# A change to a kernel

A Trainium2 kernel in raw Bass. Each change is traced through the code before it is run; then its result is given, and at the end why.

## The inputs

From the reference program:

~~~python
D_MODEL = 1024
BATCH = 1
SEQ = 128
DEPTH = 2
DEC_BATCH = 1
DEC_SEQ = 256
PAST_LEN = 128
GRID_W = 64
D_CONV = D_MODEL // 4
D_HYENA = D_MODEL // 4
D_ATTN = D_MODEL - D_CONV - D_HYENA
DIFF_DK = 64
N_HEADS = D_ATTN // (2 * DIFF_DK)
DIFF_DV = 2 * DIFF_DK
IN_COLS = 2 * D_CONV + 3 * D_HYENA + 3 * D_ATTN
CONV_WIDTH = 31
SHORT_WIDTH = 3
HYENA_ORDER = 2
HYENA_EMB = 17
HYENA_BANDS = (HYENA_EMB - 1) // 2
HYENA_HIDDEN = 64
HYENA_MIN_DECAY = math.log(1e-2) / 1.5
HYENA_MAX_DECAY = math.log(1e-2) / 0.3
N_EXPERTS = 64
TOP_K = 8
N_GROUPS = 8
TOPK_GROUPS = 4
GROUP_SCORE_TOP = 2
D_EXPERT = 256
D_SHARED = 256
ROUTED_SCALE = 2.5
EXPERT_BLOCK = 128
Q_BLOCK = 128
ROPE_BASE = 10000.0
EPS = 1e-6
N_MOD = 6
kernel_name = 'diff_hymba_flow_step'
~~~

The reference program's inputs, by name, type and shape:

~~~text
x_prompt: float32 [1, 128, 1024]
x_sample: float32 [1, 256, 1024]
cache_k: float32 [1, 2, 4, 128, 128]
cache_v: float32 [1, 2, 4, 128, 128]
c: float32 [1, 1024]
c_ctx: float32 [1024]
w_mod: float32 [2, 1024, 6144]
b_mod: float32 [2, 6144]
g_pre_mix: float32 [2, 1024]
g_post_mix: float32 [2, 1024]
g_pre_ffn: float32 [2, 1024]
g_post_ffn: float32 [2, 1024]
w_in: float32 [2, 1024, 2816]
w_out: float32 [2, 1024, 1024]
conv_w: float32 [2, 31, 256]
conv_b: float32 [2, 256]
conv_ln_g: float32 [2, 256]
conv_ln_b: float32 [2, 256]
hy_short_w: float32 [2, 3, 768]
hy_short_b: float32 [2, 768]
hy_w1: float32 [2, 17, 64]
hy_b1: float32 [2, 64]
hy_w2: float32 [2, 64, 64]
hy_b2: float32 [2, 64]
hy_freq: float32 [2, 64]
hy_w3: float32 [2, 64, 1024]
hy_bias: float32 [2, 2, 256]
lam_q1: float32 [2, 64]
lam_k1: float32 [2, 64]
lam_q2: float32 [2, 64]
lam_k2: float32 [2, 64]
subln_g: float32 [2, 128]
router_w: float32 [2, 1024, 64]
router_b: float32 [2, 64]
exp_w_gate: float32 [2, 64, 1024, 256]
exp_w_up: float32 [2, 64, 1024, 256]
exp_w_down: float32 [2, 64, 256, 1024]
sh_w_gate: float32 [2, 1024, 256]
sh_w_up: float32 [2, 1024, 256]
sh_w_down: float32 [2, 256, 1024]
~~~

## The kernel

This version passes the check below. Parts that the changes do not touch are left out, as marked.

~~~python
import math
from contextlib import ExitStack
import concourse.bass as bass
from concourse import mybir
F32 = mybir.dt.float32
F32R = mybir.dt.float32r
ALU = mybir.AluOpType
ACT = mybir.ActivationFunctionType
AX = mybir.AxisListType.X
P = 128
DM = 1024
KD = DM // P
DEPTH = 2
NT = 3
TOK = NT * P
# ... lines 16 to 23 left out
NE = 64
DE = 256
# ... lines 26 to 31 left out
NPC = 6
BIG = 1.0e30
REPL = -3.0e38
# ... lines 35 to 63 left out
    def do(self, ins, sem):
        self.sig(ins, sem)
        self.wait(sem)
def build(nc, I, O):
    lam_init = [0.8 - 0.6 * math.exp(-0.3 * l) for l in range(DEPTH)]
    with ExitStack() as ctx:
        def sb(name, shape, dt=F32, c=ctx):
            return c.enter_context(nc.sbuf_tensor(name, shape, dt))
        X = sb("X", [P, NT, DM])
        with ExitStack() as ht:
            HT = sb("HT", [P, KD, TOK], c=ht)
        YH = sb("YH", [P, DM], F32R)
        YL = sb("YL", [P, DM], F32R)
        SCAT = sb("SCAT", [P, 2, TOK], F32R)
        sb("unused", [P, KD * TOK - 2 * DM - 2 * TOK])
        RING = sb("RING", [P, SLOTS * CHW])
        GROW = sb("GROW", [P, 2, DM])
# ... lines 81 to 88 left out
        SCR = sb("SCR", [P, 1088])
        RSM = sb("RSM", [P, 200])
        NRD = sb("NRD", [P, 1], mybir.dt.int32)
        IDX = sb("IDX", [P, 2], mybir.dt.int32)
        h_rows = nc.dram_tensor("h_rows", [TOK, DM], F32, kind="Internal").ap()
        PASSED = sb("PASSED", [1, 32])
        with ExitStack() as mx:
# ... lines 96 to 102 left out
            KS = sb("KS", [P, NT, 2, 2, 256], c=mx)
            QT = sb("QT", [P, NH, TOK], c=mx)
            KT = sb("KT", [P, NH, 512], c=mx)
            VC = sb("VC", [P, NH, P], c=mx)
# ... lines 107 to 113 stand in the diff
            WDH = sb("WDH", [P, 2, 2, 512], F32R, c=me)
            WDL = sb("WDL", [P, 2, 2, 512], F32R, c=me)
            EH = sb("EH", [P, 2, KD, P], F32R, c=me)
            EL = sb("EL", [P, 2, KD, P], F32R, c=me)
            AH = sb("AH", [P, 2, P], F32R, c=me)
            AL = sb("AL", [P, 2, P], F32R, c=me)
            SEL_ = sb("SELT", [P, NT, P], F32R, c=me)
            RHE = sb("RHE", [P, NT, 4], F32R, c=me)
            RH = sb("RH", [P, NT, NE, 2], F32R, c=me)
        RS3 = SCR[:, 0:192].rearrange("p (t e) -> p t e", t=NT)
        SEL = SCR[:, 192:384].rearrange("p (t e) -> p t e", t=NT)
        MAX8 = SCR[:, 384:576].rearrange("p (t g e) -> p t g e", t=NT, g=8)
        WTOK = SCR[:, 576:768].rearrange("p (t e) -> p t e", t=NT)
        SELM = SCR[:, 768:960].rearrange("p (t e) -> p t e", t=NT)
        MSK = SCR[:, 960:1024]
        REP = SCR[:, 1024:1088]
        GSC = RSM[:, 0:24].rearrange("p (t g) -> p t g", t=NT)
        CM1 = RSM[:, 24:88].rearrange("p (i j) -> p i j", i=8)
        CM2 = RSM[:, 88:152].rearrange("p (i j) -> p i j", i=8)
        RNK, PEN, TOP = RSM[:, 152:160], RSM[:, 160:168], RSM[:, 168:176]
        SUM = RSM[:, 176:178]
# ... lines 135 to 142 stand in the diff
            return CST[0:rows, a:b]
        def par(name, rows=P):
            a, b = PAR[name]
            return PR[0:rows, a:b]
        ident = cst("ident")
# ... lines 148 to 171 left out
        def piece(q, b):
            if q < 4:
                ks = slice(2 * q, 2 * q + 2)
# ... lines 175 to 185 left out
        class Mix:
            def __init__(self, l):
# ... lines 188 to 191 left out
                self.pe_piece = sem(f"pe_piece_{l}")
# ... lines 193 to 221 left out
                self.a_y = sem(f"a_y_{l}")
                self.y_ready = sem(f"y_ready_{l}")
                self.sc_done = sem(f"sc_done_{l}")
        mixes = [Mix(l) for l in range(DEPTH)]
        (pe_hid, pe_filt, pe_spec, mod_used, mod_half, pe_mod, pe_grow, pe_hT, pe_u, pe_ztr, pe_zspec, pe_conv, pe_ln, pe_qk,
         pe_S, pe_PT, pe_O, pe_OT, pe_y, pe_rt, pe_tk, pe_pos) = map(sem, (
# ... lines 228 to 234 left out
        (d_cond, d_fr, d_arg, d_filt, d_mod, d_ms, d_xn, d_hT, d_u, d_cv, d_sc, d_rope, d_ln, d_zs, d_gate,
         d_max, d_P, d_oms, d_on, d_yms, d_x, d_rt, d_tk, d_pos, d_res, d_lam) = map(sem, (
# ... lines 237 to 240 left out
        K_FILT, K_MOD, K_AU, K_DU, K_CV, K_SC, K_ROPE, K_LN, K_ZS, K_GATE, K_P, K_RT, K_POS = (
# ... lines 242 to 254 left out
        def _(sp):
# ... lines 256 to 281 left out
            def routed(m, l, e, b, before):
                sp.wait_ge(m.w_split, (NPC - 1) * before)
                sp.wait_ge(m.w_split4, before)
# ... lines 285 to 288 left out
            for l in range(DEPTH):
# ... lines 290 to 308 left out
                for t in range(NT):
                    sp.wait_ge(a_tk, 3 * l + t + 1)
                    sp.wait_ge(d_tk, 3 * l + t + 1)
                    sp.dma_start(h_rows[t * P:(t + 1) * P], HTOK[:, t, :]).then_inc(m.h_out, 16)
                routed(m, l, 1, 0, 1)
                sp.wait_ge(d_pos, K_POS * (l + 1))
# ... lines 315 to 317 left out
                with sp.Fori(0, NE // 2 - 1) as i:
                    routed(m, l, 2 * i + 2, 1, 2 * i + 2)
                    routed(m, l, 2 * i + 3, 0, 2 * i + 3)
                with sp.If(rounds > 1):
                    with sp.Fori(1, rounds) as r:
                        with sp.Fori(0, NE // 2) as i:
                            routed(m, l, 2 * i, 1, r * NE + 2 * i)
                            routed(m, l, 2 * i + 1, 0, r * NE + (2 * i + 1))
                sp.wait_ge(m.w_split, rounds * (NE * (NPC - 1)) + (NPC - 1))
                sp.wait_ge(m.w_split4, rounds * NE + 1)
# ... lines 328 to 336 left out
        def _(pool):
# ... lines 338 to 342 left out
            def mixture_pool(l):
# ... lines 344 to 349 left out
                def split(E, b):
                    after(m.w_round, NPC * E + (NPC + 5))
                    src, high, low = piece(4, b)
                    nc.gpsimd.tensor_tensor(low, src, high.bitcast(F32), ALU.subtract).then_inc(m.w_split4, 1)
                def select(E, e, free=True):
# ... lines 355 to 360 left out
                    for t in range(NT):
                        nc.gpsimd.tensor_scalar(SEL_[:, t, :], cst("iota")[:, 0:P], PCOL[:, t:t + 1], None,
                                                ALU.is_equal).then_inc(m.p_sel, 1)
# ... lines 364 to 369 left out
                def step(E, e, b, prev=True, nxt=True, nxt2=True):
                    if nxt2:
                        select(E + 2, e + 2)
                    if prev:
                        after(m.sc_done, E - 1)
                    after(m.d_list, E + 1)
                    nc.gpsimd.tensor_scalar(SCAT[:, b, :], cst("iota"), LST[:, b, 3:4], None, ALU.is_equal).then_inc(m.p_scat, 1)
                    if nxt2:
                        gather(E + 2, b)
# ... lines 379 to 386 stand in the diff
                    gather(E0, 0, free=not first)
                    select(E0 + 1, 1)
                    gather(E0 + 1, 1, free=not first)
                    split(E0, 1)
                    step(E0, 0, 0, prev=False)
                    step(E0 + 1, 1, 1, prev=False)
                    with pool.Fori(1, NE // 2 - 1) as i:
                        step(2 * i + E0, 2 * i, 0)
                        step(2 * i + (E0 + 1), 2 * i + 1, 1)
# ... lines 396 to 401 stand in the diff
                with pool.If(rounds > 1):
                    with pool.Fori(1, rounds) as r:
                        nc.gpsimd.tensor_scalar(POS, POS, -float(P), None, ALU.add).then_inc(m.p_shift, 1)
                        after(m.p_shift, r)
                        a_round(NE * r, False)
# ... lines 407 to 419 left out
        def _(pe):
# ... lines 421 to 427 left out
            def mod_chunk(l, i):
# ... lines 429 to 433 left out
                sec, part = divmod(i, 2)
                for hf in range(2):
                    if part == 0 and sec > 0:
                        pe.wait_ge(a_mod, 12 * l + 2 * sec - 1 + hf)
                    for c in range(4):
                        mm = nc.tensor.matmul(PS[hf][0:2, :], COND[:, 4 * part + c, :], w[:, c, hf * 512:(hf + 1) * 512],
                                              start=(part == 0 and c == 0), stop=(part == 1 and c == 3))
                    if hf == 0:
                        if part == 1:
                            mm.then_inc(mod_half, 1)
                mm.then_inc(mod_used, 1)
                if part == 0 and sec > 0:
                    mod_columns(l, sec - 1)
            def spectra(l, q):
# ... lines 448 to 451 left out
                for part, f in ((0, FA), (1, FB)):
                    if q == 0:
                        w = cst("cf1" if part == 0 else "sf1")
                        mm = nc.tensor.matmul(PS[b + part][:, :], w, f[:, 0, :], start=True, stop=True)
                    else:
                        w = cst("cf2" if part == 0 else "sf2").rearrange("p (t f) -> p t f", t=2)
                        for t in range(2):
                            mm = nc.tensor.matmul(PS[b + part][:, :], w[:, t, (q - 1) * P:q * P], f[:, 1 + t, :],
                                                  start=(t == 0), stop=(t == 1))
                mm.then_inc(pe_spec, 1)
            def gate_rows(l, r):
                for cond in range(2):
                    if cond == 1:
                        pe.wait_ge(a_grow, 4 * (2 * l + r) + 2)
                    for k in range(KD):
                        mm = nc.tensor.matmul(PS[6 + k // 4][:, (k % 4) * P:(k % 4 + 1) * P],
                                              GC[:, r, k, cond:cond + 1].to_broadcast([P, P]), ident,
# ... lines 469 to 502 left out
            def split_down(m, E, hf):
                if hf == 0:
                    pe.wait_ge(m.w_split4, E + 2)
                else:
                    pe.wait_ge(m.w_split, (NPC - 1) * E + 2 * (NPC - 1))
            def mixture_pe(l):
                m = mixes[l]
                for t in range(NT):
                    pe.wait_ge(m.sh_el, t + 1)
                    if t == 0:
                        pe.wait_ge(a_rt, l + 1)
                    for q in range(4):
# ... lines 515 to 530 stand in the diff
                    mm.then_inc(m.sh_at, 1)
                    pe.wait_ge(m.sh_al, t + 1)
                    if t == 0:
                        pe.wait_ge(a_tk, 3 * (l + 1))
                        pe.wait_ge(d_tk, 3 * (l + 1))
                    for hf in range(2):
# ... lines 537 to 542 stand in the diff
                        pe.wait_ge(m.rows_in[b], n)
                    else:
                        pe.wait_ge(m.a_eh, 2 * E + 1)
                        pe.wait_ge(m.d_el, 2 * E + 1)
                    for c in range(4):
                        k = 4 * h + c
                        mm = nc.tensor.transpose(PS[7][:, c * P:(c + 1) * P], XG[:, b, k * P:(k + 1) * P], ident)
                    mm.then_inc(m.pe_rows, 1)
                def lists(E):
                    pe.wait_ge(m.p_sel, NT * E + NT)
# ... lines 553 to 569 stand in the diff
                        pe.wait_ge(m.w_split, (NPC - 1) * E + (NPC + q))
                        if q == 0 or (q == 2 and not nxt):
                            pe.wait_ge(m.a_eh, 2 * E + (q // 2 + 1))
                            pe.wait_ge(m.d_el, 2 * E + (q // 2 + 1))
# ... lines 574 to 588 stand in the diff
                    else:
                        pe.wait_ge(m.y_ready, 2 * E)
                    if nxt2:
                        lists(E + 2)
                    pe.wait_ge(m.d_act, E + 1)
                    for j in range(2):
# ... lines 595 to 601 stand in the diff
                            pe.wait_ge(m.d_al, E + 1)
# ... lines 603 to 608 stand in the diff
                    lists(E0 + 1)
                    pe.wait_ge(m.d_list, E0 + 2)
                    rows(E0, 0, 0, 16 * half + 16)
                    rows(E0, 1, 0, None)
                    step(E0, 0, 16 * half + 16, prev=False)
                    step(E0 + 1, 1, 16 * half + 32)
                    with pe.Fori(1, NE // 2 - 1) as i:
                        step(2 * i + E0, 0, 16 * i + (16 * half + 16))
# ... lines 617 to 623 stand in the diff
                        a_round(NE * r, NE // 2 * r)
            for l in range(DEPTH):
                pe.wait_ge(const_in, 32)
                pe.wait_ge(par_in, 16 * (l + 1))
# ... lines 628 to 635 left out
                for t in range(NT):
# ... lines 637 to 639 left out
                    for half in range(2):
                        mm = nc.tensor.matmul(PS[b + half][:, :], HID[:, 4, t * P:(t + 1) * P],
                                              par("w3", 64)[:, half * 512:(half + 1) * 512], start=True, stop=True)
# ... lines 643 to 656 left out
                for n in range(10):
# ... lines 658 to 661 left out
                    w = RING[:, (i % SLOTS) * CHW + (n % 4) * DM:(i % SLOTS) * CHW + (n % 4 + 1) * DM].rearrange(
# ... lines 663 to 679 left out
                for c in range(2):
                    mm = nc.tensor.matmul(PS[6][:, 0:TOK], cst("mean"), CN[:, c, :], start=(c == 0), stop=(c == 1))
# ... lines 682 to 694 left out
                    mm = nc.tensor.matmul(PS[6][:, 0:TOK], cst("mean"), SG[:, c, :], start=(c == 0), stop=(c == 1))
# ... lines 696 to 804 left out
        def _(act):
            own = Own(act)
            sc = nc.scalar
            def grow(l, r):
                g = GROW[:, :, :].rearrange("t c (q k) -> t c k q", k=KD)
                for cond in range(2):
                    act.wait_ge(pe_grow, 2 * (2 * l + r) + cond + 1)
                    for b in range(2):
                        own.sig(sc.activation(g[:, cond, 4 * b:4 * b + 4, :],
                                              PS[6 + b][:, :].rearrange("t (k q) -> t k q", k=4), ACT.Copy), a_grow)
            def squares(l, r):
                if l + r > 0:
                    act.wait_ge(d_x, 6 * l + 3 * r)
                for t in range(NT):
                    own.wait(a_ss)
                    own.sig(sc.activation(SCR[:, 0:DM], X[:, t, :], ACT.Square, accum_out=ST[:, t:t + 1]), a_ss)
            def features(l, r):
                for k in range(KD):
                    act.wait_ge(pe_hT, 8 * (2 * l + r) + k + 1)
                    own.sig(sc.activation(HT[:, k, 0:P], PS[4 + k % 2][:, 0:P], ACT.Identity,
                                          bias=MODC[:, 3 * r, k, 0:1], scale=ASC[:, r, k, 0:1]), a_hT)
            def y_squares(l, r, ready):
                for t in range(NT):
                    for hf in range(2):
                        ready(t, hf)
                        own.sig(sc.activation(SCR[:, 0:512], PS[2 * t + hf][:, :], ACT.Square,
                                              accum_out=ST[:, 6 + 2 * t + hf:7 + 2 * t + hf]), a_yss)
                        own.wait(a_yss)
            def mixture_act(l):
# ... lines 834 to 836 left out
                def rnd(q, b):
                    src, high, _ = piece(q, b)
                    sc.activation(high, src, ACT.Copy).then_inc(m.w_round, 1)
                def tokens(t):
                    if t == 2:
                        act.wait_ge(m.sh_gu, 1)
                    sc.activation(EH[:, t % 2, :, :], HT[:, :, t * P:(t + 1) * P], ACT.Copy).then_inc(m.sh_eh, 1)
# ... lines 844 to 848 left out
                for n in range(6):
                    if n % 2 == 0:
                        act.wait_ge(pe_tk, 6 * l + n + 1)
                        own.sig(sc.activation(HTOK[:, n // 2, 0:512], PS[n][:, :], ACT.Copy), a_tk)
                    if n < 4:
                        rnd(2 + n, 0)
# ... lines 855 to 863 stand in the diff
                        tokens(2)
                    act.wait_ge(m.sh_at, t + 1)
                    if t > 0:
                        act.wait_ge(m.sh_dn, t)
                    sc.activation(AH[:, :, :].rearrange("p j s -> p (j s)"), PS[7][:, 0:DE], ACT.Copy).then_inc(m.sh_ah, 1)
                rounds = act.value_load(NRD[0:1, 0:1], min_val=1, max_val=NT)
                def rows(E, h, b):
                    act.wait_ge(m.pe_rows, 2 * E + (h + 1))
                    sc.activation(EH[:, b, 4 * h:4 * h + 4, :].rearrange("p k s -> p (k s)"), PS[7][:, :],
                                  ACT.Copy).then_inc(m.a_eh, 1)
                def step(E, b, raw_n, prev=True, nxt=True):
# ... lines 875 to 895 stand in the diff
                    raws(1, 48 * half + 48)
                    for q in range(NPC):
                        rnd(q, 1)
# ... lines 899 to 905 stand in the diff
                    step(E0 + (NE - 2), 0, 48 * half + (48 * (NE // 2 - 1) + 96))
                    step(E0 + (NE - 1), 1, None, nxt=False)
                    act.wait_ge(m.sc_done, E0 + NE)
                act.wait_ge(m.sh_dn, NT)
                a_round(0, 0)
                with act.If(rounds > 1):
                    with act.Fori(1, rounds) as r:
                        a_round(NE * r, NE // 2 * r)
            act.wait_ge(const_in, 32)
            own.sig(sc.activation(COND[:, :, :].rearrange("p k c -> p (k c)"), cst("cond"), ACT.Sigmoid), a_cond)
            for l in range(DEPTH):
                act.wait_ge(par_in, 16 * (l + 1))
                squares(l, 0)
                for n in range(2):
                    act.wait_ge(d_arg, 8 * l + 4 * (n + 1))
                    own.sig(sc.activation(HID[:, 3 + n, :], HID[:, 2, :], ACT.Sin, scale=2 * math.pi), a_hid)
                act.wait_ge(d_fr, 5 * (l + 1))
                own.sig(sc.activation(ST[:, 34:36], ST[:, 32:34], ACT.Exp), a_lam)
                def mod_rows(sec):
                    for hf in range(2):
# ... lines 926 to 929 left out
                        sc.activation(MROW[:, sec % 2, hf * 512:(hf + 1) * 512], PS[hf][0:2, :], ACT.Copy).then_inc(a_mod, 1)
                mod_rows(0)
                mod_rows(1)
                for q in range(NT):
                    act.wait_ge(pe_spec, NT * l + q + 1)
                    for part in range(2):
                        own.sig(sc.activation(KS[:, q, part, :, :].rearrange("p o n -> p (o n)"),
                                              PS[2 + 2 * (q % 2) + part][:, :], ACT.Copy), a_spec)
# ... lines 938 to 945 left out
                for n in range(19):
# ... lines 947 to 949 left out
                    if n < 4:
                        own.sig(sc.activation(SG[:, n // 2, :], PS[n % 6][:, 0:TOK], ACT.Sigmoid), a_u)
                    elif n < 10:
                        own.sig(sc.activation(RW[:, n - 4, 1:1 + P], PS[n % 6][:, 0:P], ACT.Copy), a_u)
                        own.sig(sc.activation(RW[:, n - 4, 2 + P:2 + P + 256], PS[n % 6][:, P:TOK], ACT.Copy), a_u)
                    else:
                        c, t = divmod(n - 10, 3)
                        if n == 10:
                            act.wait_ge(pe_spec, NT * (l + 1))
                        own.sig(sc.activation(QKV[:, t, 512 * c:512 * (c + 1)], PS[n % 6][:, :], ACT.Copy), a_u)
                for h in range(NH):
                    act.wait_ge(pe_qk, 8 * l + 2 * h + 1)
                    own.sig(sc.activation(QT[:, h, :], PS[(2 * h) % 4][:, 0:TOK], ACT.Copy), a_qk)
                    act.wait_ge(pe_qk, 8 * l + 2 * h + 2)
                    own.sig(sc.activation(KT[:, h, 0:P], PS[(2 * h + 1) % 4][:, 0:P], ACT.Copy), a_qk)
                    own.sig(sc.activation(KT[:, h, 2 * P:4 * P], PS[(2 * h + 1) % 4][:, P:TOK], ACT.Copy), a_qk)
# ... lines 966 to 978 left out
                for i in range(NUN + 2):
                    if i < NUN:
# ... lines 981 to 985 left out
                        for c in range(2):
                            own.sig(sc.activation(EX[:, i % 2, c, 0:kn * P], PS[2 * (i % 2) + c][:, 0:kn * P], ACT.Exp,
                                                  bias=ST[:, 46 + 2 * (i % 2) + c:47 + 2 * (i % 2) + c], scale=DK ** -0.5,
                                                  accum_out=ST[:, 50 + 2 * (i % 2) + c:51 + 2 * (i % 2) + c]), a_exp)
                    if 1 <= i <= NUN:
# ... lines 991 to 993 left out
                        own.sig(sc.activation(PT[:, u % 2, 0:kn * P], PS[4][:, 0:kn * P], ACT.Copy), a_PT)
                        act.wait_ge(pe_O, NUN * l + u + 1)
                        own.wait(a_oss)
                        own.sig(sc.activation(SCR[:, 0:P], PS[5][:, 0:P], ACT.Square,
                                              accum_out=ST[:, 56 + u % 2:57 + u % 2]), a_oss)
                    if i >= 2:
# ... lines 1000 to 1002 left out
                        own.sig(sc.activation(YT[:, 4 + h, t * P:(t + 1) * P], PS[6][:, 0:P], ACT.Identity,
                                              scale=ST[:, 38:39]), a_OT)
                own.wait(a_oss)
                def y_ready(t, hf):
                    act.wait_ge(pe_y, 6 * l + 3 * hf + t + 1)
                y_squares(l, 0, y_ready)
# ... lines 1009 to 1012 left out
                own.sig(sc.activation(RS3, PS[6][:, 0:NT * NE].rearrange("p (t e) -> p t e", t=NT), ACT.Sigmoid), a_rt)
# ... lines 1014 to 1019 left out
        def _(dve):
# ... lines 1021 to 1023 left out
            def normalise(l, r):
                dve.wait_ge(a_ss, 3 * (2 * l + r + 1))
                do(v.tensor_scalar(ST[:, 3:6], ST[:, 0:3], 1.0 / DM, EPS, ALU.mult, ALU.add), d_ms)
# ... lines 1027 to 1029 left out
            def features(l, r):
                for k in range(KD):
                    dve.wait_ge(pe_hT, 8 * (2 * l + r) + k + 1)
                    sig(v.tensor_scalar(HT[:, k, P:TOK], PS[k % 4][:, P:TOK], ASC[:, r, k, 1:2], MODC[:, 3 * r, k, 1:2],
                                        ALU.mult, ALU.add), d_hT)
            def residual(l, r):
                dve.wait_ge(a_yss, 12 * l + 6 * (r + 1))
                s = ST[:, 6:12].rearrange("p (t h) -> p t h", h=2)
                do(v.tensor_tensor(ST[:, 18:21], s[:, :, 0], s[:, :, 1], ALU.add), d_yms)
                do(v.tensor_scalar(ST[:, 12:15], ST[:, 18:21], 1.0 / DM, EPS, ALU.mult, ALU.add), d_yms)
                dve.wait_ge(p_pow, K_POW * l + POW[f"y{r}"])
                dve.wait_ge(a_grow, 4 * (2 * l + r + 1))
                for t in range(NT):
                    c = 0 if t == 0 else 1
                    for hf in range(2):
                        cols = slice(hf * 512, (hf + 1) * 512)
                        do(v.scalar_tensor_tensor(out=SCR[:, cols], in0=PS[2 * t + hf][:, :], scalar=ST[:, 15 + t:16 + t],
# ... lines 1047 to 1080 stand in the diff
                    do(v.tensor_copy(RH[:, c, :, 0], w), d_pos)
                    do(v.tensor_tensor(RH[:, c, :, 1], w, RH[:, c, :, 0].bitcast(F32), ALU.subtract), d_pos)
                    do(v.tensor_copy(RHE[:, c, 2:3], cst("tokid")[:, c:c + 1]), d_pos)
                    do(v.tensor_scalar(RHE[:, c, 3:4], cst("tokid")[:, c:c + 1], 0.0, None, ALU.mult), d_pos)
                dve.wait_ge(pe_pos, l + 1)
                before = PS[7][:, 0:NT * NE].rearrange("p (t e) -> p t e", t=NT)
                do(v.scalar_tensor_tensor(out=POS, in0=before, scalar=256.0, in1=SELM, op0=ALU.mult, op1=ALU.mult), d_pos)
                do(v.tensor_tensor(POS, POS, SELM, ALU.add), d_pos)
                do(v.tensor_scalar(POS, POS, -1.0, None, ALU.add), d_pos)
                do(v.tensor_reduce(RSM[:, 190:191], PS[7][:, NT * NE:(NT + 1) * NE], AX, ALU.max), d_pos)
                do(v.tensor_scalar(RSM[:, 191:192], RSM[:, 190:191], P / 256.0, 1.0, ALU.is_gt, ALU.add), d_pos)
                do(v.tensor_scalar(RSM[:, 192:193], RSM[:, 190:191], 2 * P / 256.0, RSM[:, 191:192], ALU.is_gt, ALU.add), d_pos)
                do(v.tensor_copy(NRD[:, :], RSM[:, 192:193]), d_pos)
            def mixture_dve(l):
                m = mixes[l]
                def split(n, q, b):
                    dve.wait_ge(m.w_round, n)
                    src, high, low = piece(q, b)
                    v.tensor_tensor(low, src, high.bitcast(F32), ALU.subtract).then_inc(m.w_split, 1)
                def tokens(t):
                    dve.wait_ge(m.sh_eh, t + 1)
                    v.tensor_tensor(EL[:, t % 2, :, :], HT[:, :, t * P:(t + 1) * P], EH[:, t % 2, :, :].bitcast(F32),
                                    ALU.subtract).then_inc(m.sh_el, 1)
                dve.wait_ge(kv_out, 32 * (l + 1))
                tokens(0)
                split(1, 0, 0)
                split(2, 1, 0)
                for t in range(NT):
                    dve.wait_ge(pe_tk, 6 * l + 2 * t + 2)
                    sig(v.tensor_copy(HTOK[:, t, 512:1024], PS[2 * t + 1][:, :]), d_tk)
# ... lines 1111 to 1119 stand in the diff
                    v.tensor_tensor(ACTV, PS[6][:, DE:2 * DE], ACTV, ALU.mult).then_inc(m.sh_act, 1)
                    if t == 0:
                        tokens(2)
# ... lines 1123 to 1128 stand in the diff
                    high, low = [x[:, b, 4 * h:4 * h + 4, :].rearrange("p k s -> p (k s)") for x in (EH, EL)]
                    v.tensor_tensor(low, PS[7][:, :], high.bitcast(F32), ALU.subtract).then_inc(m.d_el, 1)
                def lst(E, b, old=True):
                    dve.wait_ge(m.pe_list, E + 1)
# ... lines 1133 to 1135 left out
                    dve.wait_ge(m.d_lcp, E + 1)
                    v.tensor_tensor(LST[:, b, 0:1], LST[:, b, 1:2], LST[:, b, 2:3], ALU.add).then_inc(m.d_lw, 1)
                    v.tensor_copy(IDX[:, b:b + 1], LST[:, b, 3:4]).then_inc(m.d_list, 1)
                def step(E, b, nxt=True, nxt2=True):
# ... lines 1140 to 1148 stand in the diff
                    dve.wait_ge(m.d_lw, E + 1)
                    dve.wait_ge(m.a_sig, E + 1)
                    v.scalar_tensor_tensor(out=ACTV, in0=PS[6][:, 0:DE], scalar=LST[:, b, 0:1], in1=SGM,
                                           op0=ALU.mult, op1=ALU.mult).then_inc(m.d_a1, 1)
                    dve.wait_ge(m.d_a1, E + 1)
                    v.tensor_tensor(ACTV, PS[6][:, DE:2 * DE], ACTV, ALU.mult).then_inc(m.d_act, 1)
                    nsplit(2)
                    dve.wait_ge(m.a_h, E + 1)
                    v.tensor_tensor(AL[:, :, :].rearrange("p j s -> p (j s)"), PS[7][:, 0:DE],
                                    AH[:, :, :].rearrange("p j s -> p (j s)").bitcast(F32), ALU.subtract).then_inc(m.d_al, 1)
                    if nxt2:
                        lst(E + 2, b)
# ... lines 1161 to 1168 stand in the diff
                        lst(E0 + e, e, old=not first)
                    for q in (0, 1, 2, 3, 5):
                        split(NPC * E0 + (NPC + q + 1), q, 1)
                    for h in range(2):
                        rows(E0, h, 0)
                    step(E0, 0)
                    step(E0 + 1, 1)
                    with dve.Fori(1, NE // 2 - 1) as i:
                        step(2 * i + E0, 0)
                        step(2 * i + (E0 + 1), 1)
                    step(E0 + (NE - 2), 0, nxt2=False)
                    step(E0 + (NE - 1), 1, nxt=False, nxt2=False)
                    dve.wait_ge(m.sc_done, E0 + NE)
                a_round(0, True)
                with dve.If(rounds > 1):
                    with dve.Fori(1, rounds) as r:
                        a_round(NE * r, False)
            dve.wait_ge(const_in, 32)
            dve.wait_ge(a_cond, 1)
            do(v.tensor_tensor(COND[:, :, :].rearrange("p k c -> p (k c)"), COND[:, :, :].rearrange("p k c -> p (k c)"),
                               cst("cond"), ALU.mult), d_cond)
            for l in range(DEPTH):
# ... lines 1191 to 1196 left out
                do(v.tensor_reduce(ST[:, 32:34], FW[:, 0:P].rearrange("p (a b) -> p a b", a=2), AX, ALU.add), d_fr)
                for n in range(2):
# ... lines 1199 to 1201 left out
                    do(v.tensor_scalar(HID[:, 0, :], PS[7][0:64, 0:TOK], FRS[:, 0:1], FRS[:, 1 + n:2 + n], ALU.mult, ALU.add), d_arg)
                    do(v.tensor_scalar(HID[:, 1, :], HID[:, 0, :], MAGIC, -MAGIC, ALU.add, ALU.add), d_arg)
                    do(v.tensor_tensor(HID[:, 2, :], HID[:, 0, :], HID[:, 1, :], ALU.subtract), d_arg)
                    do(v.tensor_scalar(HID[:, 2, :], HID[:, 2, :], 0.4999999, -0.4999999, ALU.min, ALU.max), d_arg)
                dve.wait_ge(a_lam, l + 1)
                do(v.tensor_scalar(ST[:, 36:37], ST[:, 34:35], ST[:, 35:36], lam_init[l], ALU.subtract, ALU.add), d_lam)
                win = cst("win").rearrange("p (t n) -> p t n", t=NT)
                win0 = cst("win0").rearrange("p (t n) -> p t n", t=NT)
                two = lambda ap: ap.rearrange("p (o n) -> p o n", o=2)
                for t in range(NT):
                    dve.wait_ge(pe_filt, NT * l + t + 1)
                    b = 2 + 2 * (t % 2)
                    sig(v.tensor_tensor(two(FW), two(PS[b][:, :]), win[:, t, :].unsqueeze(1).to_broadcast([P, 2, 256]), ALU.mult), d_filt)
                    do(v.tensor_tensor(two(BW), two(PS[b + 1][:, :]), win0[:, t, :].unsqueeze(1).to_broadcast([P, 2, 256]), ALU.mult), d_filt)
                    sig(v.tensor_tensor(FA[:, t, :], FW, BW, ALU.add), d_filt)
                    do(v.tensor_tensor(FB[:, t, :], FW, BW, ALU.subtract), d_filt)
                normalise(l, 0)
                dve.wait_ge(pe_mod, l + 1)
                do(v.tensor_tensor(MODC[:, :, :, :].rearrange("p s k c -> p (s k) c"),
                                   PS[6][:, 0:96].rearrange("p (s c) -> p s c", c=2),
                                   par("bmod").unsqueeze(2).to_broadcast([P, 48, 2]), ALU.add), d_mod)
                for r in range(2):
                    gpre = par(f"gpre{r + 1}").unsqueeze(2).to_broadcast([P, KD, 2])
                    gpost = par(f"gpost{r + 1}").unsqueeze(2).to_broadcast([P, KD, 2])
                    do(v.tensor_scalar(ASC[:, r, :, :], MODC[:, 3 * r + 1, :, :], 1.0, None, ALU.add), d_mod)
# ... lines 1227 to 1260 left out
                                sig(v.tensor_scalar(dst, src, sw[:, c, 0:1], par("sb")[:, c:c + 1], ALU.mult, ALU.add), d_sc)
# ... lines 1262 to 1456 left out
~~~

## The check

Each version is built for the chip and then run in the instruction-level simulator with its race detector on. The run must end, and the outputs must be finite and agree with the reference within bounds. A version can fail by a data race, a semaphore race, a deadlock, NaN or inf, wrong values, a read of memory that it has not written, or a refusal by the build. The simulator fills memory that was never written with NaN and refuses most reads of bytes that still belong to an earlier tile. The race detector takes semaphore waits and drains, with what follows from them, as order. Queue order serves between TensorE's matmuls and transposes, except in the row-tile case below; on another engine it does not order a compute instruction's write after an earlier compute instruction's read, whatever the distance. It also counts as data races, when nothing orders them, two engines on one PSUM bank and 32-partition quadrant, reads included; two matmuls from different row tiles of one tiling mode into one bank and quadrant; and two Pool instructions in which different Q7 cores both read or both write the same 16 partitions, the cores being counted from each operand's start partition. A wait on an engine's compute instruction covers its earlier compute instructions. Most reads of SBUF or PSUM bytes last written under another tensor's name are refused, padding included.

## Change 1, to the kernel above

~~~diff
--- before.py
+++ after.py
@@ -107,7 +107,13 @@
             YS = sb("YS", [P, NT, 2, 256], c=mx)
             ON = sb("ON", [P, 2, P], c=mx)
         with ExitStack() as me:
-            HTOK = sb("HTOK", [P, NT, DM], c=me)
+            with ExitStack() as hs:
+                HTOK = sb("HTOK", [P, NT, DM], c=hs)
+            YH1 = sb("YH1", [P, DM], F32R, c=me)
+            YL1 = sb("YL1", [P, DM], F32R, c=me)
+            sb("unused1", [P, (NT - 2) * DM], c=me)
+            ACTV = sb("ACTV", [P, DE], c=me)[:, :]
+            SGM = sb("SGM", [P, DE], c=me)[:, :]
             XG = sb("XG", [P, 2, DM], c=me)
             WGH = sb("WGH", [P, KD, 512], F32R, c=me)
             WGL = sb("WGL", [P, KD, 512], F32R, c=me)
@@ -135,8 +141,7 @@
         LST = RSM[:, 180:188].rearrange("p (b c) -> p b c", b=2)
         PCOL = RSM[:, 194:197]
         POS = RS3
-        ACTV = SCR[:, 192:448]
-        SGM = SCR[:, 448:704]
+        YHb, YLb = (YH, YH1), (YL, YL1)
         PS = [ctx.enter_context(nc.psum_tensor(f"PS{i}", [P, 512], F32)) for i in range(8)]
         def cst(name, rows=P):
             a, b = CONST[name]
@@ -379,8 +384,6 @@
                     if nxt:
                         split(E + 1, b)
                 def a_round(E0, first):
-                    if first:
-                        split(E0 - 1, 0)
                     select(E0, 0, free=not first)
                     if first:
                         pool.wait_ge(m.h_out, 16 * NT)
@@ -396,6 +399,7 @@
                     step(E0 + (NE - 2), NE - 2, 0, nxt2=False)
                     step(E0 + (NE - 1), NE - 1, 1, nxt=False, nxt2=False)
                     after(m.sc_done, E0 + NE)
+                split(-1, 0)
                 pool.wait_ge(d_pos, K_POS * (l + 1))
                 rounds = pool.value_load(NRD[0:1, 0:1], min_val=1, max_val=NT)
                 a_round(0, True)
@@ -515,16 +519,6 @@
                         pe.wait_ge(m.w_split, q + 1)
                         mm = gate_up(m, q, t % 2)
                     mm.then_inc(m.sh_gu, 1)
-                    if t == 0:
-                        pe.wait_ge(d_rt, K_RT * (l + 1))
-                        for a in range(NT + 1):
-                            n = min(a + 1, NT)
-                            for c in range(n):
-                                w = cst("before") if c == a else cst("mean")
-                                mm = nc.tensor.matmul(PS[7][:, a * NE:(a + 1) * NE], w, SELM[:, c, :],
-                                                      start=(c == 0), stop=(c == n - 1))
-                        mm.then_inc(pe_pos, 1)
-                        pe.wait_ge(d_pos, K_POS * (l + 1))
                     pe.wait_ge(m.sh_act, t + 1)
                     for j in range(2):
                         mm = nc.tensor.transpose(PS[7][:, j * P:(j + 1) * P], ACTV.rearrange("p (q j) -> p j q", j=2)[:, j, :], ident)
@@ -537,6 +531,15 @@
                         split_down(m, -1, hf)
                         mm = down(hf, PS[2 * t + hf][:, :])
                     mm.then_inc(m.sh_dn, 1)
+                pe.wait_ge(d_rt, K_RT * (l + 1))
+                for a in range(NT + 1):
+                    n = min(a + 1, NT)
+                    for c in range(n):
+                        w = cst("before") if c == a else cst("mean")
+                        mm = nc.tensor.matmul(PS[7][:, a * NE:(a + 1) * NE], w, SELM[:, c, :],
+                                              start=(c == 0), stop=(c == n - 1))
+                mm.then_inc(pe_pos, 1)
+                pe.wait_ge(d_pos, K_POS * (l + 1))
                 rounds = pe.value_load(NRD[0:1, 0:1], min_val=1, max_val=NT)
                 def rows(E, h, b, n):
                     if h == 0:
@@ -553,17 +556,17 @@
                     for t in range(NT):
                         mm = nc.tensor.matmul(PS[7][:, 256:260], SEL_[:, t, :], RHE[:, t, :], start=(t == 0), stop=(t == NT - 1))
                     mm.then_inc(m.pe_list, 1)
-                def scatter(E, b, tiles):
-                    if 0 in tiles:
+                def scatter(E, b, parts):
+                    if 0 in parts:
                         pe.wait_ge(m.y_ready, 2 * E + 2)
                         pe.wait_ge(m.p_scat, E + 1)
-                    for t in tiles:
-                        for hf in range(2):
-                            cols = slice(hf * 512, (hf + 1) * 512)
-                            w = SCAT[:, b, t * P:(t + 1) * P]
-                            nc.tensor.matmul(PS[2 * t + hf][:, :], w, YH[:, cols], start=False, stop=False, skip_group_check=True)
-                            mm = nc.tensor.matmul(PS[2 * t + hf][:, :], w, YL[:, cols], start=False, stop=True, skip_group_check=True)
-                    if NT - 1 in tiles:
+                    for part in parts:
+                        t, hf = divmod(part, 2)
+                        cols = slice(hf * 512, (hf + 1) * 512)
+                        w = SCAT[:, b, t * P:(t + 1) * P]
+                        nc.tensor.matmul(PS[part][:, :], w, YHb[b][:, cols], start=False, stop=False, skip_group_check=True)
+                        mm = nc.tensor.matmul(PS[part][:, :], w, YLb[b][:, cols], start=False, stop=True, skip_group_check=True)
+                    if 5 in parts:
                         mm.then_inc(m.sc_done, 1)
                 def step(E, b, n, prev=True, nxt=True, nxt2=True):
                     for q in range(4):
@@ -574,15 +577,15 @@
                         if q == 0 and prev:
                             pe.wait_ge(m.y_ready, 2 * E - 1)
                         gate_up(m, q, b).then_inc(m.pe_piece, 1)
-                        if q == 0 and nxt:
+                        if q == 1 and nxt:
                             pe.wait_ge(m.a_eh, 2 * E + 2)
                             pe.wait_ge(m.d_el, 2 * E + 2)
                             if prev:
                                 pe.wait_ge(m.y_ready, 2 * E)
-                        if q in (0, 2) and nxt:
-                            rows(E + 1, q // 2, 1 - b, n)
+                        if q in (1, 2) and nxt:
+                            rows(E + 1, q - 1, 1 - b, n)
                     if prev:
-                        scatter(E - 1, 1 - b, (0, 1))
+                        scatter(E - 1, 1 - b, (0, 1, 2))
                     if nxt:
                         pe.wait_ge(m.a_eh, 2 * E + 4)
                         pe.wait_ge(m.d_el, 2 * E + 4)
@@ -595,7 +598,7 @@
                         mm = nc.tensor.transpose(PS[7][:, j * P:(j + 1) * P], ACTV.rearrange("p (q j) -> p j q", j=2)[:, j, :], ident)
                     mm.then_inc(m.pe_at, 1)
                     if prev:
-                        scatter(E - 1, 1 - b, (2,))
+                        scatter(E - 1, 1 - b, (3, 4))
                     for hf in range(2):
                         split_down(m, E, hf)
                         if hf == 0:
@@ -603,6 +606,8 @@
                         if hf == 1 and nxt2:
                             pe.wait_ge(m.d_list, E + 3)
                         down(hf, PS[6 + hf][:, :]).then_inc(m.pe_piece, 1)
+                    if prev:
+                        scatter(E - 1, 1 - b, (5,))
                 def a_round(E0, half):
                     lists(E0)
                     pe.wait_ge(m.d_list, E0 + 1)
@@ -617,7 +622,7 @@
                         step(2 * i + (E0 + 1), 1, 16 * i + (16 * half + 32))
                     step(E0 + (NE - 2), 0, 16 * half + 8 * NE, nxt2=False)
                     step(E0 + (NE - 1), 1, None, nxt=False, nxt2=False)
-                    scatter(E0 + (NE - 1), 1, (0, 1, 2))
+                    scatter(E0 + (NE - 1), 1, range(6))
                 a_round(0, 0)
                 with pe.If(rounds > 1):
                     with pe.Fori(1, rounds) as r:
@@ -855,9 +860,7 @@
                 tokens(1)
                 for t in range(NT):
                     act.wait_ge(m.sh_gu, t + 1)
-                    if t == 0:
-                        act.wait_ge(d_pos, K_POS * (l + 1))
-                    else:
+                    if t > 0:
                         act.wait_ge(m.sh_a1, t)
                     sc.activation(SGM, PS[6][:, 0:DE], ACT.Sigmoid).then_inc(m.sh_sig, 1)
                     if t == 0:
@@ -875,21 +878,23 @@
                     for q in range(4):
                         if nxt and q == 0:
                             raws(b, raw_n)
-                        if q in (0, 3) and nxt:
-                            rows(E + 1, q // 3, 1 - b)
-                        if q == 3 or nxt:
-                            act.wait_ge(m.pe_piece, NPC * E + (q + 1))
                         if q == 3:
+                            if nxt:
+                                rows(E + 1, 1, 1 - b)
+                            act.wait_ge(m.pe_piece, NPC * E + 4)
                             sc.activation(SGM, PS[6][:, 0:DE], ACT.Sigmoid).then_inc(m.a_sig, 1)
                         if nxt:
+                            if q == 1:
+                                rows(E + 1, 0, 1 - b)
+                            act.wait_ge(m.pe_piece, NPC * E + (q + 1))
                             rnd(q, b)
                     act.wait_ge(m.pe_at, E + 1)
                     sc.activation(AH[:, :, :].rearrange("p j s -> p (j s)"), PS[7][:, 0:DE], ACT.Copy).then_inc(m.a_h, 1)
                     for hf in range(2):
                         act.wait_ge(m.pe_piece, NPC * E + (5 + hf))
                         if hf == 0 and prev:
-                            act.wait_ge(m.sc_done, E)
-                        sc.activation(YH[:, hf * 512:(hf + 1) * 512], PS[6 + hf][:, :], ACT.Copy).then_inc(m.a_y, 1)
+                            act.wait_ge(m.sc_done, E - 1)
+                        sc.activation(YHb[b][:, hf * 512:(hf + 1) * 512], PS[6 + hf][:, :], ACT.Copy).then_inc(m.a_y, 1)
                         if nxt:
                             rnd(4 + hf, b)
                 def a_round(E0, half):
@@ -899,7 +904,7 @@
                     for h in range(2):
                         rows(E0, h, 0)
                     step(E0, 0, 48 * half + 96, prev=False)
-                    step(E0 + 1, 1, 48 * half + 96)
+                    step(E0 + 1, 1, 48 * half + 96, prev=False)
                     with act.Fori(1, NE // 2 - 1) as i:
                         step(2 * i + E0, 0, 48 * i + (48 * half + 96))
                         step(2 * i + (E0 + 1), 1, 48 * i + (48 * half + 96))
@@ -1047,34 +1052,34 @@
                                                   in1=GROW[:, c, cols], op0=ALU.mult, op1=ALU.mult), d_res)
                         ins = v.tensor_tensor(X[:, t, cols], X[:, t, cols], SCR[:, cols], ALU.add)
                         do(ins, d_x if hf == 1 else d_res)
-            def route():
+            def scores():
                 do(v.tensor_tensor(SEL, RS3, par("rb").unsqueeze(1).to_broadcast([P, NT, NE]), ALU.add), d_rt)
                 for t in range(NT):
                     for g in range(8):
                         sig(v.max(MAX8[:, t, g, :], SEL[:, t, 8 * g:8 * g + 8]), d_rt)
                 own.wait(d_rt)
                 do(v.tensor_tensor(GSC, MAX8[:, :, :, 0], MAX8[:, :, :, 1], ALU.add), d_rt)
-                for t in range(NT):
-                    gj = GSC[:, t, :].unsqueeze(1).to_broadcast([P, 8, 8])
-                    gi = GSC[:, t, :].unsqueeze(2).to_broadcast([P, 8, 8])
-                    do(v.tensor_tensor(CM1, gj, gi, ALU.is_gt), d_rt)
-                    do(v.tensor_tensor(CM2, gj, gi, ALU.is_equal), d_rt)
-                    do(v.tensor_tensor(CM2, CM2, cst("tri").rearrange("p (i j) -> p i j", i=8), ALU.mult), d_rt)
-                    do(v.tensor_tensor(CM1, CM1, CM2, ALU.add), d_rt)
-                    do(v.tensor_reduce(RNK, CM1, AX, ALU.add), d_rt)
-                    do(v.tensor_scalar(RNK, RNK, 4.0, None, ALU.is_lt), d_rt)
-                    do(v.tensor_scalar(PEN, RNK, BIG, -BIG, ALU.mult, ALU.add), d_rt)
-                    msk = MSK.rearrange("p (g e) -> p g e", g=8)
-                    sel = SEL[:, t, :].rearrange("p (g e) -> p g e", g=8)
-                    do(v.tensor_tensor(msk, sel, RNK.unsqueeze(2).to_broadcast([P, 8, 8]), ALU.mult), d_rt)
-                    do(v.tensor_tensor(msk, msk, PEN.unsqueeze(2).to_broadcast([P, 8, 8]), ALU.add), d_rt)
-                    do(v.max(TOP, MSK), d_rt)
-                    do(v.match_replace(REP, TOP, MSK, REPL), d_rt)
-                    do(v.tensor_scalar(SELM[:, t, :], REP, REPL, None, ALU.is_equal), d_rt)
-                    do(v.tensor_tensor(WTOK[:, t, :], RS3[:, t, :], SELM[:, t, :], ALU.mult), d_rt)
-                    do(v.tensor_reduce(SUM[:, 0:1], WTOK[:, t, :], AX, ALU.add), d_rt)
-                    do(v.reciprocal(SUM[:, 1:2], SUM[:, 0:1]), d_rt)
-                    do(v.tensor_scalar(WTOK[:, t, :], WTOK[:, t, :], SUM[:, 1:2], 2.5, ALU.mult, ALU.mult), d_rt)
+            def route(t):
+                gj = GSC[:, t, :].unsqueeze(1).to_broadcast([P, 8, 8])
+                gi = GSC[:, t, :].unsqueeze(2).to_broadcast([P, 8, 8])
+                do(v.tensor_tensor(CM1, gj, gi, ALU.is_gt), d_rt)
+                do(v.tensor_tensor(CM2, gj, gi, ALU.is_equal), d_rt)
+                do(v.tensor_tensor(CM2, CM2, cst("tri").rearrange("p (i j) -> p i j", i=8), ALU.mult), d_rt)
+                do(v.tensor_tensor(CM1, CM1, CM2, ALU.add), d_rt)
+                do(v.tensor_reduce(RNK, CM1, AX, ALU.add), d_rt)
+                do(v.tensor_scalar(RNK, RNK, 4.0, None, ALU.is_lt), d_rt)
+                do(v.tensor_scalar(PEN, RNK, BIG, -BIG, ALU.mult, ALU.add), d_rt)
+                msk = MSK.rearrange("p (g e) -> p g e", g=8)
+                sel = SEL[:, t, :].rearrange("p (g e) -> p g e", g=8)
+                do(v.tensor_tensor(msk, sel, RNK.unsqueeze(2).to_broadcast([P, 8, 8]), ALU.mult), d_rt)
+                do(v.tensor_tensor(msk, msk, PEN.unsqueeze(2).to_broadcast([P, 8, 8]), ALU.add), d_rt)
+                do(v.max(TOP, MSK), d_rt)
+                do(v.match_replace(REP, TOP, MSK, REPL), d_rt)
+                do(v.tensor_scalar(SELM[:, t, :], REP, REPL, None, ALU.is_equal), d_rt)
+                do(v.tensor_tensor(WTOK[:, t, :], RS3[:, t, :], SELM[:, t, :], ALU.mult), d_rt)
+                do(v.tensor_reduce(SUM[:, 0:1], WTOK[:, t, :], AX, ALU.add), d_rt)
+                do(v.reciprocal(SUM[:, 1:2], SUM[:, 0:1]), d_rt)
+                do(v.tensor_scalar(WTOK[:, t, :], WTOK[:, t, :], SUM[:, 1:2], 2.5, ALU.mult, ALU.mult), d_rt)
             def slots(l):
                 for c in range(NT):
                     w = WTOK[:, c, :]
@@ -1111,9 +1116,9 @@
                     split(3 + t + t // 2, 2 + t + t // 2, 0)
                 tokens(1)
                 dve.wait_ge(a_rt, l + 1)
-                route()
-                slots(l)
+                scores()
                 for t in range(NT):
+                    route(t)
                     dve.wait_ge(m.sh_sig, t + 1)
                     v.tensor_tensor(ACTV, PS[6][:, 0:DE], SGM, ALU.mult).then_inc(m.sh_a1, 1)
                     dve.wait_ge(m.sh_a1, t + 1)
@@ -1123,6 +1128,7 @@
                     dve.wait_ge(m.sh_ah, t + 1)
                     v.tensor_tensor(AL[:, :, :].rearrange("p j s -> p (j s)"), PS[7][:, 0:DE],
                                     AH[:, :, :].rearrange("p j s -> p (j s)").bitcast(F32), ALU.subtract).then_inc(m.sh_al, 1)
+                slots(l)
                 rounds = dve.value_load(NRD[0:1, 0:1], min_val=1, max_val=NT)
                 def rows(E, h, b):
                     dve.wait_ge(m.a_eh, 2 * E + (h + 1))
@@ -1140,9 +1146,9 @@
                     def nsplit(q):
                         if nxt:
                             split(NPC * E + (2 * NPC + q + 1), q, b)
+                    nsplit(0)
                     if nxt:
                         rows(E + 1, 0, 1 - b)
-                    nsplit(0)
                     nsplit(1)
                     if nxt:
                         rows(E + 1, 1, 1 - b)
@@ -1161,8 +1167,8 @@
                     nsplit(3)
                     for hf in range(2):
                         dve.wait_ge(m.a_y, 2 * E + (hf + 1))
-                        v.tensor_tensor(YL[:, hf * 512:(hf + 1) * 512], PS[6 + hf][:, :],
-                                        YH[:, hf * 512:(hf + 1) * 512].bitcast(F32), ALU.subtract).then_inc(m.y_ready, 1)
+                        v.tensor_tensor(YLb[b][:, hf * 512:(hf + 1) * 512], PS[6 + hf][:, :],
+                                        YHb[b][:, hf * 512:(hf + 1) * 512].bitcast(F32), ALU.subtract).then_inc(m.y_ready, 1)
                     nsplit(5)
                 def a_round(E0, first):
                     for e in range(2):
~~~

### Trace

1. Hunks in order, without judgement.
 - Allocation: `HTOK` moves to an inner stack `hs`; `YH1`, `YL1` and `unused1` follow, and `ACTV`, `SGM` become own tensors instead of slices of `SCR`.
 - `YHb`, `YLb` select by slot.
 - Pool: `split(-1, 0)` moves ahead of the `d_pos` wait.
 - PE: the position matmuls on `PS[7]`, with the `d_rt` and `d_pos` waits, move from shared tile 0 to after the shared loop.
 - PE: `scatter` goes by bank part; row transposes move to q = 1, 2; scatter parts spread as (0,1,2), (3,4), (5).
 - Act: the `d_pos` wait at t = 0 is removed; `rows` and `rnd` are reordered; the `sc_done` wait becomes E - 1; step E0+1 gets `prev=False`.
 - DVE: `route` splits into `scores` and `route(t)`; `slots(l)` moves after the shared loop; `nsplit(0)` goes before `rows`; `YLb[b]` is written.

2. Space and names. `HTOK` was 3*1024 floats. `YH1` + `YL1` + `unused1` = 1024 + 1024 + 1024, the same bytes. Growth is 2*256 floats = 2048 bytes per partition; sizes such as `SLOTS * CHW` are left out, so the total cannot be formed. `YH1` is written in halves by Act and `YL1` by DVE before any scatter reads them. The store of `HTOK` to `h_rows` signals `m.h_out`, Pool waits `16 * NT` on it before its gathers, and the rows then reach PE and Act before `YH1` is written, so the overlay is ordered. In layer 1 `HTOK` is wholly rewritten (Act 0:512, DVE 512:1024) before the store reads it.

3. Moved Pool split. `after(m.w_round, NPC * E + (NPC + 5))` with E = -1 asks for 5. Act has done rnd 0 and 1 (as DVE's `split(1, 0, 0)` and `split(2, 1, 0)` imply), then n = 0, 1, 2 rounds 2, 3, 4, so piece 4 is the fifth. PE's `split_down(m, -1, 0)` waits `w_split4` >= 1. Could the moved `pe_pos` now form a cycle? Pool posts that split before its own `d_pos` wait, so the shared `down` can run and PE reaches `pe_pos`. No cycle. Whether Act waits for the layer's cache stores before rounding into this region lies in omitted lines.

4. Shared loop, PE and DVE. t = 0: DVE does `scores()`, `route(0)`, waits `sh_sig` 1, writes `ACTV`. PE transposes into `PS[7]`, Act copies to `AH`, DVE subtracts into `AL` and posts `sh_al` 1; PE waits for it before `down`. t = 1: Act waits `sh_a1` 1 before rewriting `SGM`; DVE has passed `sh_ah` 1, which follows `sh_at` 1, before rewriting `ACTV`. t = 2 is alike. `SEL` and `MAX8` in `SCR` now survive while later tiles are routed, because `ACTV` and `SGM` no longer lie over them. The number of `d_rt` increments is the same.

5. Positions after the loop. PE has waited `sh_al` 3, so Act's and DVE's reads of `PS[7]` are over before the position matmuls write 256 columns there. `slots` starts with `RH` and `RHE`, then waits `pe_pos`; PE waits only `d_rt` before `pe_pos`. Both sides proceed, and PE then waits `d_pos` before its `value_load`.

6. The removed Act wait. Before, `if t == 0: act.wait_ge(d_pos, K_POS * (l + 1))` did two jobs: it protected `SGM` in `SCR`, and it stood ahead of `rounds = act.value_load(NRD[0:1, 0:1], min_val=1, max_val=NT)`. The first job is gone with the new `SGM`. Who does the second now?
 - The Act code from the loop's end is fully printed: `act.wait_ge(m.sh_at, t + 1)`, `act.wait_ge(m.sh_dn, t)`, the `AH` copy, then the `value_load`.
 - At t = 2 the waits are `sh_gu` 3, `sh_a1` 2, `sh_at` 3, `sh_dn` 2.
 - `sh_at` 3 implies `sh_act` 3, that is, DVE up to its third `ACTV` product. DVE writes `NRD` in `slots(l)`, by `do(v.tensor_copy(NRD[:, :], RSM[:, 192:193]), d_pos)`, after its third `AL` subtraction.
 - That subtraction itself waits `sh_ah` 3, which Act's last copy posts. So the write lies after everything Act has waited for.
 - `act.wait_ge(m.sh_dn, NT)` comes after the load and would not reach `d_pos` either, since PE posts `sh_dn` 3 before the position matmuls.
 
 Nothing orders Act's read of `NRD` before or after DVE's write. In time the read comes first: DVE still has the `AL` subtraction, the `RH` splits, PE's position matmuls and the reductions to do. In layer 0 the load reads bytes that no printed line has written; in layer 1 it reads layer 0's count.

7. The other readers of `NRD`: Pool waits `d_pos` before its load, PE too, SP waits `d_pos` after `routed(m, l, 1, 0, 1)`, and DVE's `do` waits on its own write. Only Act is bare.

8. Expert steps. For step E, Act waits `sc_done` E - 1, meaning scatter(E-2) has finished with the same slot: E = 2 waits 1, E = 63 waits 62. E = 1 uses slot 1, unread so far in round 0; in the next round E = 65 follows the closing `act.wait_ge(m.sc_done, E0 + NE)` of 64. PE posts `sc_done` once, on part 5, and parts 0..5 each occur once, on banks 0..5.

9. Row order. In step E, PE at q = 1 waits `a_eh` and `d_el` 2E+2 and `y_ready` 2E, then transposes rows(E+1, 0) into `PS[7]`. Act at q = 1 waits `pe_rows` 2E+3 and copies, then waits piece 6E+2. PE's h = 1 transposes at q = 2 wait `a_eh` 2E+3; Act takes them at q = 3. DVE does nsplit(0), rows 0, nsplit(1), rows 1, matching Act's order of rnd 0, row copy, rnd 1. E = 63 has `nxt` false and keeps its q = 2 wait. No cycle appears here.

10. Weighing. The unordered pair on `NRD` exists on every schedule, in layer 0 already, before the first expert step; nothing earlier in the printed code fails. The forecast is a data race between Act's `value_load` and DVE's `tensor_copy`. The main rival is a refusal of the same load as a read of unwritten or out-of-range contents, depending on whether an int32 register load is checked that way and on any unseen initialisation of `NRD`.

Verdict before the run: it fails with a data race (chance of passing: 3 in 100).

### Result

The version read memory that it had not written, or went out of bounds.

~~~text
RuntimeError: Attempt to read data for sbuf tensor NRD (id: 24) accessed memory that's uninitialized
~~~

## Trying a fix

Step 6 already found the pair. NRD in the message is the tensor of `rounds = act.value_load(NRD[0:1, 0:1], min_val=1, max_val=NT)`; the removed `d_pos` wait left that load ahead of `slots(l)`. Reported is the uninitialized read it foresaw in layer 0. The load needs the full `d_pos` count.

~~~diff
--- before.py
+++ after.py
@@ -870,4 +870,5 @@
                         act.wait_ge(m.sh_dn, t)
                     sc.activation(AH[:, :, :].rearrange("p j s -> p (j s)"), PS[7][:, 0:DE], ACT.Copy).then_inc(m.sh_ah, 1)
+                act.wait_ge(d_pos, K_POS * (l + 1))
                 rounds = act.value_load(NRD[0:1, 0:1], min_val=1, max_val=NT)
                 def rows(E, h, b):
~~~

The wait counts the copy into `NRD`, the last `d_pos` signal of `slots(l)`, so every load now follows its write. Act waits after its third `AH` copy, and DVE and PE need nothing later from Act to reach `pe_pos` and `d_pos`, so no cycle arises. No count or space changes. The risk left is a second fault in the shifted allocation or in the expert steps, which the first run never reached; a pass is likely. Chance of passing: 85 in 100.

The patched version passed the check.

The run confirms that the added wait before Act's `value_load` ends the refused read and that the two layers then agree with the reference; the patched version was not run on a chip. The patch cures the fault and adds no more order than the load needs. It keeps the move of `slots(l)` behind the shared loop, and of the printed readers of `NRD` only Act's needed mending. No run tested the other hunks alone.

## Why change 1 failed

The check refuses most reads of bytes that were never written, a register load included. Before the change, `if t == 0: act.wait_ge(d_pos, K_POS * (l + 1))` in Act's shared loop protected both `SGM` in `SCR` and the later load of the round count.

A chip would be harmed (not run). The Trainium skill's architecture overview says that engines synchronise only through semaphores. Act could take a garbage or previous-layer `rounds`, and then run a different number of rounds from the other engines.

The trace in hindsight. Steps 6 and 7 found the right line and the missing wait; step 10 ranked the outcomes wrongly. It forecast "a data race between Act's `value_load` and DVE's `tensor_copy`" and made the unwritten read a rival that depends "on whether an int32 register load is checked that way and on any unseen initialisation of `NRD`".

Step 6 already said that "in time the read comes first". The check's text makes no exception for a dtype or a register load. In layer 0 the read is met before the write that would complete a racing pair.

The allocation `NRD = sb("NRD", [P, 1], mybir.dt.int32)` and its single printed writer, in `slots`, pointed to a read of unwritten memory before the run. The trace claimed no second fault, and the patched version showed none.

To carry over. When a change removes a semaphore wait or moves a producer later, list every later read or write on that engine which the wait also covered, and every read of the moved result on any engine, register loads included. If the only writer now comes after the first read of a fresh tensor, expect an unwritten read before a reported race.
